# A change to a kernel

A Trainium2 kernel in raw Bass. Each change is traced through the code before it is run; then its result is given, and at the end why.

## The inputs

From the reference program:

~~~python
D_MODEL = 1024
BATCH = 1
SEQ = 1024
DEPTH = 2
DEC_BATCH = 8
DEC_SEQ = 4
PAST_LEN = 4096
PAGE_SIZE = 128
N_MIXERS = 2
HEAD_DIM = 64
A_HEADS = 12
A_KV_HEADS = 4
A_GROUP = A_HEADS // A_KV_HEADS
WINDOW = 128
BLOCK = 128
W_BUF = min(WINDOW, PAST_LEN)
B_WIDTH = 768
B_GROUPS = 4
B_GROUP_DIM = B_WIDTH // B_GROUPS
CHUNK = 128
X_HEADS = 4
X_WIDTH = X_HEADS * HEAD_DIM
N_MEM = 256
D_FF = 2816
CONV_W = 3
N_A = (DEPTH + 1) // 2
N_B = DEPTH // 2
A_Q = A_HEADS * HEAD_DIM
A_KV = A_KV_HEADS * HEAD_DIM
A_IN = A_Q + 2 * A_KV + X_WIDTH
A_OUT = A_Q + X_WIDTH
B_IN = 2 * B_WIDTH + X_WIDTH
B_OUT = B_WIDTH + X_WIDTH
EPS = 1e-6
NEG = -1e30
kernel_name = 'swa_sink_gmlp_chunk_memattn_convffn_step'
~~~

The reference program's inputs, by name, type and shape:

~~~text
x_prompt: float32 [1, 1024, 1024]
x_sample: float32 [8, 4, 1024]
cache_win_k: float32 [1, 8, 128, 4, 64]
cache_win_v: float32 [1, 8, 128, 4, 64]
cache_mem_k: float32 [2, 8, 256, 4, 64]
cache_mem_v: float32 [2, 8, 256, 4, 64]
state_conv: float32 [2, 8, 2, 2816]
mem_prompt: float32 [1, 256, 1024]
norm1_g: float32 [2, 1024]
norm2_g: float32 [2, 1024]
mem_norm_g: float32 [2, 1024]
w_in_a: float32 [1, 1024, 1536]
q_norm_a: float32 [1, 64]
k_norm_a: float32 [1, 64]
sinks_a: float32 [1, 12]
w_out_a: float32 [1, 1024, 1024]
w_in_b: float32 [1, 1024, 1792]
v_norm_b: float32 [1, 768]
w_s_b: float32 [1, 4, 128, 128]
b_s_b: float32 [1, 4, 128]
w_out_b: float32 [1, 1024, 1024]
w_mem_kv: float32 [2, 1024, 512]
xq_norm: float32 [2, 64]
xk_norm: float32 [2, 64]
w_ffn_in: float32 [2, 1024, 5632]
conv_w: float32 [2, 3, 2816]
conv_b: float32 [2, 2816]
w_down: float32 [2, 2816, 1024]
~~~

## The kernel

This version passes the check below. Parts that the changes do not touch are left out, as marked.

~~~python
from contextlib import ExitStack
import concourse.bass as bass
from concourse import mybir
F32 = mybir.dt.float32
F32R = mybir.dt.float32r
ACT = mybir.ActivationFunctionType
ALU = mybir.AluOpType
AX = mybir.AxisListType.X
P = 128
D_MODEL = 1024
KD = D_MODEL // P
SEQ = 1024
DEC_BATCH = 8
DEC_SEQ = 4
TS = DEC_BATCH * DEC_SEQ
T = TS + SEQ
NCH = 3
CH = T // NCH
# ... lines 19 to 40 left out
S_OUTB = S_INB + IN_B
S_FFN[1] = S_OUTB + OUT_U
N_STREAM = S_FFN[1] + FFN_UNITS
SEL_ALL = 10
ALL_ROW = 20
NSEL = 11
N_SSQ = (KD - 1) * NCH
X_PIECES = [0, 0, 3, 6, 9, 12, 16, 20, 24]
RING = 4
KEYS_S = BLOCK + TS
def unit_tiles(layer):
    return list(range(IN_A)) if layer == 0 else [12, 13, *range(6, 12), *range(6)]
def stat_tiles(layer):
# ... lines 54 to 61 stand in the diff
    return s_i, q % NCH, 6 + q % 2, parts[q - 2] if q >= 2 else None, for_tiles
def piece(w, e):
    return (e % NCH, e // NCH) if w == 0 else (e // KD, e % KD)
def piece_index(w, c, k):
    return NCH * k + c if w == 0 else KD * c + k
def item_pairs(layer):
    out = [("mem", p, 2 * b) for p in range(2) for b in range(NB // 2)]
    if layer == 0:
        out += [("swa", q, 2 * b) for q in range(6) for b in range(NB // 2)]
    return out
# ... lines 72 to 78 stand in the diff
ACT_STEPS = ({1: "window exp", 2: "memory exp", 3: "window turn", 4: "new turn", 5: "memory turn",
              6: "window values", 7: "memory values"},
             {1: "memory exp", 3: "memory turn", 4: "memory values"})
DVE_STEPS = ({0: "window top", 1: "memory top", 2: "window sums", 3: "memory sums", 8: "first outputs",
              9: "last outputs"},
             {0: "memory top", 2: "memory sums", 5: "last outputs"})
POOL_STEPS = ({2: "window norm", 3: "memory norm"}, {2: "memory norm"})
CUT_ORDER = ([6, 7, 0, 1, 2, 3, 4, 5], [0, 1, 2, 3, 4, 5, 6, 7])
def step_of(steps, layer, it):
    return steps[layer].get(it - SAMPLE_AT[layer])
def mem_tile(layer, p):
    return (8 if layer == 0 else 12) + p
def out_tile(layer, k):
    return k if k < 6 else mem_tile(layer, k - 6)
def hybrid_step(nc, d, o, slopes):
    ctx = ExitStack()
    with ctx:
# ... lines 96 to 111 left out
        ident = put("ident", [P, P])
        sel = put("sel", [P, NSEL, 32])
        gain = put("gain", [P, 6, KD])
        hgain = put("hgain", [P, 6])
        qgain = put("qgain", [P, 3])
# ... lines 117 to 159 left out
        sel_t = put("sel_t", [3 * 32, NSEL, P])
# ... lines 161 to 172 left out
        k_tok = put("k_tok", [TS, 256])
        sp_new = put("sp_new", [TS, 3, P])
# ... lines 175 to 180 left out
        ws4 = put("ws4", [TS, 4, TS])
        bb = put("bb", [P, 6, P])
        bb4 = put("bb4", [P, 6, TS])
# ... lines 184 to 211 left out
        rstd = put("rstd", [96, CH])
# ... lines 213 to 216 left out
        ps = ctx.enter_context(nc.psum_tensor("ps", [P, 8, 512], F32))
# ... lines 218 to 243 left out
        mem_sqd, mem_sum, mem_st, mem_root, mem_rs, mem_bc = (sem(f"mem_{n}") for n in
            ("squared", "summed", "stat", "root", "rstd", "spread"))
# ... lines 246 to 250 left out
        mx = []
        gate_names = ("gate_in", "masked", "gate_turned", "gate_taken", "gate_mixed", "gate_biased", "gate_mult",
                      "gelud")
        for l in range(2):
            names = ("z_sq", "z_stat", "z_root", "z_rstd", "z_spread", "z_normed", "turned", "turned_taken",
# ... lines 256 to 260 left out
            mx.append({n: sem(f"{n}{l}") for n in names if l == 1 or n not in gate_names})
# ... lines 262 to 268 left out
        CONST_LOADS = [("ident", ident), ("sel", sel), ("gain", gain), ("hgain", hgain), ("vgain", vgain),
# ... lines 270 to 274 left out
        def _(sp):
# ... lines 276 to 284 left out
            m = mx[0]
# ... lines 286 to 294 left out
            sp.wait_ge(m["z_normed"], 30)
            sp.dma_start(o["win_k_p"], z[:, 6:8, T - BLOCK:T]).then_inc(outs, 16)
            sp.wait_ge(m["turned_taken"], 6)
            for b in range(DEC_BATCH):
                rows = slice(DEC_SEQ * b, DEC_SEQ * (b + 1))
                sp.dma_start(o["win_k_s"][b, BLOCK - DEC_SEQ:BLOCK], k_tok[rows, :]).then_inc(outs, 16)
# ... lines 301 to 303 left out
            sp.dma_start(s_mk[1][:, :, :, :], d["s_mk"][1]).then_inc(mx[1]["caches"], 16)
            sp.dma_start(s_mv[1][:, :, :, :], d["s_mv"][1]).then_inc(mx[1]["caches"], 16)
            stream((S_OUTB + 2) // 2, N_STREAM // 2)
        @block.gpsimd
        def _(pool):
# ... lines 309 to 352 left out
            for l in range(2):
                m = mx[l]
# ... lines 355 to 358 left out
                def make_bias(ij):
                    i, j = ij // 3, ij % 3
                    for half in range(2):
                        pool.tensor_scalar(bias[:, ij % 2, half, :], nd_p[:, :], float(slopes[6 * i + 3 * half + j]),
                                           1.0, ALU.mult, ALU.mult).then_inc(m["bias_made"], 1)
                def normalise(n):
                    kind, q, b = item(l, n)
                    w0 = BLOCK if kind == "swa" and b == 0 else 0
                    pool.wait_ge(m["recip"], n + 1)
                    for half in range(2):
                        v = se[:, n % RING, half, w0:256]
                        ins = pool.tensor_scalar(v, v, st[:, n % 4, 2, half:half + 1], 1.0, ALU.mult, ALU.mult)
                    ins.then_inc(m["normed"], 1)
                def sample_step(step):
                    if step == "window norm":
                        pool.wait_ge(m["s_recip"], 2)
                        for j in range(3):
                            v = s_p[:, j, 0:KEYS_S]
                            ins = pool.tensor_scalar(v, v, ss[:, 5, j:j + 1], 1.0, ALU.mult, ALU.mult)
                        ins.then_inc(m["s_normed"], 1)
                    if step == "memory norm":
                        pool.wait_ge(m["s_recip"], 3 if l == 0 else 1)
                        v = s_p[:, 3, :]
                        pool.tensor_scalar(v, v, ss[:, 5, 3:4], 1.0, ALU.mult, ALU.mult).then_inc(m["s_normed"], 1)
                if l == 0:
                    pool.wait_ge(m["z_normed"], 30)
                    make_bias(0)
                    make_bias(1)
                pool.memset(sp_pad[:, :, :], 0.0).then_inc(m["ppad_zeroed"], 1)
                for it, (kind, q, b) in enumerate(item_pairs(l)):
                    normalise(2 * it)
                    normalise(2 * it + 1)
                    if kind == "swa" and b == 0 and 1 <= q < 5:
                        pool.wait_ge(m["ready"], 2 * it)
                        make_bias(q + 1)
                    sample_step(step_of(POOL_STEPS, l, it))
                if l == 0:
                    low_out_and_add(1, S_OUTA, S_FFN[0])
                    low_ffn(0)
                    low_pairs(S_INB, 1)
                    add_squares(2, range(N_SSQ))
                    low_pairs(S_INB + 2, IN_B // 2 - 1)
                    mg = mx[1]
                    pool.wait_ge(mg["gate_in"], 16 * 4)
                    pool.affine_select(out=ws_t[:, :, :], in_=ws_t[:, :, :], compare_op=ALU.is_ge, fill=0.0, base=0,
                                       pattern=[[0, 4], [1, P]], channel_multiplier=-1).then_inc(mg["masked"], 1)
                    pool.affine_select(out=ws4[:, :, :], in_=ws4[:, :, :], compare_op=ALU.is_ge, fill=0.0, base=0,
                                       pattern=[[0, 4], [1, TS]], channel_multiplier=-1).then_inc(mg["masked"], 1)
# ... lines 407 to 411 left out
        def _(pe):
            def products(out, hi_w, lo_w, hi_x, lo_x, ks, first=True, last=True, landed=None):
                ins = None
                for n, k in enumerate(ks):
                    if landed is not None:
# ... lines 417 to 422 left out
            def unit(n, r, slot, w=None, early=None, after=None, cut=None):
                pe.wait_ge(prepped, n + 1)
                for c in range(NCH):
                    pe.wait_ge(freed[slot], 3 * r + c - 2)
                    if early is not None:
                        early(c)
                    t0 = c * CH
                    landed = None if w is None else \
                        (lambda k: pe.wait_ge(h_ready, KD * NCH * w + piece_index(w, c, k) + 1))
                    products(ps[:, 3 * slot + c, 0:CH],
                             lambda k: w_hi[:, slot, k * P:(k + 1) * P], lambda k: w_lo[:, slot, k * P:(k + 1) * P],
                             lambda k: h_hi[:, k, t0:t0 + CH], lambda k: h_lo[:, k, t0:t0 + CH],
                             range(KD) if cut is None else CUT_ORDER[cut],
                             landed=landed if cut is None else
                             (lambda k: pe.wait_ge(mx[cut]["o_done"], KD * c + CUT_ORDER[cut].index(k) + 1))) \
                        .then_inc(proj, 1)
                    if after is not None:
# ... lines 440 to 446 left out
            def norm_spread(w, c):
# ... lines 448 to 450 left out
                pe.matmul(ps[:, 6 + c % 2, 0:CH], sel_t[32 * c:32 * c + 32, SEL_ALL, :], rstd[32 * c:32 * c + 32, :],
                          start=True, stop=True).then_inc(spread, 1)
            def first_units(w, n, r, early=None):
# ... lines 454 to 461 left out
                unit(n + 1, r, 1, early=early, after=after)
            pe.wait_ge(consts, 16 * NCONST)
            for r in range(N_MEMU):
# ... lines 465 to 476 left out
                if r == 1:
                    pe.wait_ge(mem_rs, 1)
                    pe.wait_ge(consts2, 16)
                    pe.matmul(ps[:, 7, 0:N_MEM], sel_t[0:32, SEL_ALL, :], mem_rstd[:, :], start=True, stop=True) \
                        .then_inc(mem_bc, 1)
            def memory_step(u):
# ... lines 483 to 488 left out
                if u in (3, 4):
# ... lines 490 to 492 left out
                    for t in range(2 * (u - 3), 2 * (u - 3) + 2):
                        pe.matmul(ps[:, 7, (t % 2) * N_MEM:(t % 2 + 1) * N_MEM], sel_t[0:32, t, :], mem_rstd[:, :],
                                  start=True, stop=True).then_inc(mem_bc, 1)
                if u in (5, 6):
# ... lines 497 to 501 left out
                    for kc in range(2):
                        for t in range(2):
                            mm = pe.transpose(ps[:, 7, (kc * 2 + t) * P:(kc * 2 + t + 1) * P],
                                              mv_t[:, 2 * l + t, kc * P:(kc + 1) * P], ident[:, :])
# ... lines 506 to 508 left out
                pe.wait_ge(m["z_sq"], idx + 1)
                zs = z_sq if l == 0 else z_sq1
                for c in range(NCH):
                    mm = pe.matmul(ps[32 * c:32 * c + 32, 6, 0:CH], sel[:, sel_of(l, t), :],
                                   zs[:, idx % 2, c * CH:(c + 1) * CH], start=(idx == 0),
                                   stop=(idx == len(tiles) - 1), skip_group_check=True)
                mm.then_inc(m["z_stat"], 1)
            def sample_step(l, step):
                m = mx[l]
                def in_groups(out, stationary, moving, first, last, skip=False):
                    for par in range(2):
                        for c in range(4):
                            b = 2 * c + par
                            mm = pe.matmul(out[32 * c:32 * c + 32], stationary[:, 32 * b:32 * b + 32], moving(b),
# ... lines 523 to 528 stand in the diff
                    for j in range(3):
                        out = ps[:, 7, j * KEYS_S:(j + 1) * KEYS_S]
                        for i in range(2):
                            mm = in_groups(out, q_pad[:, j, i, :], lambda b: s_k[:, i, b, :], i == 0, i == 1)
                    mm.then_inc(m["s_scores"], 1)
                if step == "memory scores":
                    if l == 0:
                        pe.wait_ge(m["qpad_filled"], 2)
                        pe.wait_ge(m["s_biased"], 3)
                    else:
                        pe.wait_ge(m["qpad_filled"], 1)
                        pe.wait_ge(m["caches"], 16 * 2)
                    for i in range(2):
                        mm = in_groups(ps[:, 7, 0:N_MEM], q_pad[:, 0, i, :], lambda b: s_mk[l][:, i, b, :], i == 0, i == 1)
                    mm.then_inc(m["s_scores"], 1)
                if step == "window turn":
                    pe.wait_ge(m["s_normed"], 1)
                    pe.wait_ge(m["s_exped"], 2)
                    for j in range(3):
                        mm = pe.transpose(ps[:, 7, j * P:(j + 1) * P], s_p[:, j, 0:P], ident[:, :])
                    mm.then_inc(m["s_turned"], 1)
                if step == "new turn":
                    pe.wait_ge(m["s_turned_taken"], 1)
                    for j in range(3):
                        mm = pe.transpose(ps[0:TS, 7, j * P:(j + 1) * P], s_p[:, j, P:KEYS_S], ident[:, :])
                    mm.then_inc(m["s_turned"], 1)
                if step == "memory turn":
# ... lines 556 to 560 left out
                    for kc in range(2):
                        mm = pe.transpose(ps[:, 7, kc * P:(kc + 1) * P], s_p[:, 3, kc * P:(kc + 1) * P], ident[:, :])
                    mm.then_inc(m["s_turned"], 1)
                def window_values(j, at):
                    out = ps[:, 7, at:at + 256]
                    pe.matmul(out, sp_new[:, j, :], v_tok[0:TS, NB, :], start=True, stop=False, skip_group_check=True)
# ... lines 567 to 582 left out
                if step == "first outputs":
                    pe.wait_ge(m["s_o_taken"], 2)
                    for t in range(4):
                        mm = pe.transpose(ps[:, 7, t * P:(t + 1) * P], s_p[:, t % 3, (t // 3) * P:(t // 3 + 1) * P],
                                          ident[:, :])
                    mm.then_inc(m["s_o_turned"], 1)
                if step == "last outputs":
                    if l == 0:
                        pe.wait_ge(m["s_pv_taken"], 1)
                        for t in range(4, 6):
                            pe.transpose(ps[:, 7, (t - 4) * P:(t - 3) * P], s_p[:, t % 3, P:2 * P], ident[:, :])
                    else:
                        pe.wait_ge(m["s_o_taken"], 1)
                    for t in range(6, 8):
# ... lines 597 to 602 stand in the diff
                se, pt = (s_exp, p_t) if l == 0 else (s_exp1, p_t1)
                M = len(pairs)
                def scores(n):
                    kind, q, b = item(l, n)
                    if n >= 2:
                        pe.wait_ge(m["ready"] if item(l, n - 2)[0] == "swa" else m["exped"], n - 1)
                    q0 = TS + b * BLOCK
                    for half in range(2):
                        rows = slice(64 * half, 64 * half + 64)
                        out = ps[:, 2 * (n % 2) + half]
                        if kind == "swa":
                            w0 = BLOCK if b == 0 else 0
                            keys = z[rows, 6 + q // 3, q0 - BLOCK + w0:q0 + BLOCK]
# ... lines 616 to 621 left out
                def turn(n):
# ... lines 623 to 626 left out
                    for kc in range(1 if kind == "swa" and b == 0 else 0, 2):
                        for half in range(2):
                            at = (kc * 2 + half) * P
                            mm = pe.transpose(ps[:, 4 + n % 2, at:at + P], se[:, n % RING, half, kc * P:(kc + 1) * P],
                                              ident[:, :])
                    mm.then_inc(m["pturned"], 1)
                def values(n):
                    kind, q, b = item(l, n)
                    pe.wait_ge(m["pturned_taken"], n + 1)
                    if n % 2 == 0 and n >= 2:
                        pe.wait_ge(m["o_taken"], n // 2)
                    kc0 = 1 if kind == "swa" and b == 0 else 0
                    for kc in range(kc0, 2):
                        for half in range(2):
                            if kind == "swa":
                                g = 2 * (q // 3) + half
                                vals = v_tok[:, b - 1 + kc, g * HD:(g + 1) * HD]
                            else:
                                vals = mem_v[:, l, kc, (2 * q + half) * HD:(2 * q + half + 1) * HD]
                            at = (kc * 2 + half) * P
                            o0 = (n % 2) * P
                            mm = pe.matmul(ps[64 * half:64 * half + 64, 6, o0:o0 + P], vals, pt[:, n % 2, at:at + P],
# ... lines 649 to 662 stand in the diff
                    sample_step(l, step_of(PE_STEPS, l, it))
            def gate():
                m = mx[1]
                tiles = [("s", 0)] + [("p", b) for b in range(NB)]
                pe.wait_ge(m["masked"], 2)
                for n in range(NB + 2):
                    if n < NB + 1:
                        kind, b = tiles[n]
                        w = TS if kind == "s" else BLOCK
                        t0 = 0 if kind == "s" else TS + b * BLOCK
                        if n >= 1:
                            pe.wait_ge(m["gate_taken"], n)
                        out = banks(0, 2, 768)
                        for t in range(6):
                            mm = pe.transpose(out[0:w, t * P:(t + 1) * P], z[:, 6 + t, t0:t0 + w], ident[:, :])
                        mm.then_inc(m["gate_turned"], 1)
                    if n >= 1:
                        q = n - 1
                        kind, b = tiles[q]
                        w = TS if kind == "s" else BLOCK
# ... lines 683 to 699 left out
            for l in range(2):
                m = mx[l]
# ... lines 702 to 704 left out
                for u in range(2, nu):
                    def after(c):
                        q = NCH * (u - (IN_B - 3)) + c
                        s_i, _, bank, need, _ = spread_b(q)
                        pe.wait_ge(m["z_rstd"], 1)
                        if need is not None:
                            pe.wait_ge(m["z_normed"], need)
                        pe.matmul(ps[:, bank, 0:CH], sel_t[32 * c:32 * c + 32, s_i, :], rstd[32 * c:32 * c + 32, :],
                                  start=True, stop=True).then_inc(m["z_spread"], 1)
# ... lines 714 to 717 left out
                        memory_step(u)
                if l == 0:
                    for q in range(5):
                        if q == 0:
                            pe.wait_ge(freed[0], 3 * ((R_INA + IN_A) // 2))
                            pe.wait_ge(freed[1], 3 * ((R_INA + IN_A) // 2))
                        if q >= 2:
                            pe.wait_ge(m["turned_taken"], q - 1)
                        bank = 7 if q % 2 == 0 else 0
                        for b in ([2 * q, 2 * q + 1] if q < 4 else [8]):
                            w, t0 = (BLOCK, TS + b * BLOCK) if b < 8 else (TS, 0)
                            for t in range(2):
                                at = ((b % 2) * 2 + t) * P
# ... lines 731 to 754 stand in the diff
                s0, r0 = (S_OUTA, R_OUTA) if l == 0 else (S_OUTB, R_OUTB)
                for s in range(2):
                    unit(s0 + s, r0 // 2, s, cut=l if s == 0 else None)
                with pe.Fori(1, OUT_U // 2) as i:
                    for s in range(2):
                        unit(2 * i + s0 + s, i + r0 // 2, s)
                s0, r0 = S_FFN[l], R_FFN[l]
                first_units(2 * l + 1, s0, r0 // 2)
                def down(n, grp):
                    pe.wait_ge(prepped, n + 2)
                    for q in range(KD * NCH):
                        oo, c = q // NCH, q % NCH
                        if q == 0:
# ... lines 768 to 780 left out
                def group(grp, last, first=False):
# ... lines 782 to 784 left out
                    early = None if first else (lambda c: pe.wait_ge(dn_added, prev - 4 + c))
                    if not first:
                        unit(n, r, 1, early=early)
# ... lines 788 to 797 left out
        def _(act):
            def scopy(out, in_):
                return act.activation(out, in_, ACT.Copy)
# ... lines 801 to 803 left out
            act.dma_start(sel_t[:, :, :], d["sel_t"]).then_inc(consts2, 16)
# ... lines 805 to 807 left out
            def high_of_unit(n, slot, dst, free=None, turn=None):
                act.wait_ge(raw_landed[slot], 16 * (n // 2 + 1 if turn is None else turn))
                if free is not None:
                    act.wait_ge(*free)
                if turn is not None:
                    act.wait_ge(consts, 16 * NCONST)
                scopy(dst, raw[:, slot]).then_inc(hi_cut, 1)
            def high_up(n, r):
                high_of_unit(n, n % 2, w_hi[:, r % 2], (proj, 3 * (r - 1)) if r >= 2 else None)
            def square(w, e):
# ... lines 818 to 823 left out
                else:
                    p = e - NCH
                    if N_SSQ * w + p >= 4:
                        need = N_SSQ * w + p - 3 if p >= 4 else N_SSQ * w
                        act.wait_ge(ssq_added, need)
                    act.activation(sq_ring[:, p % 4], src, ACT.Square).then_inc(squared, 1)
            def norm_root(w, n, r):
# ... lines 831 to 835 left out
                for c in range(NCH):
                    act.wait_ge(spread, NCH * w + c + 1)
                    scopy(rb[:, c * CH:(c + 1) * CH], ps[:, 6 + c % 2, 0:CH]).then_inc(rb_taken, 1)
# ... lines 839 to 857 left out
            for r in range(N_MEMU):
# ... lines 859 to 863 left out
                if r == 0:
                    act.wait_ge(mem_bc, 1)
                    scopy(mem_rb[:, :], ps[:, 7, 0:N_MEM]).then_inc(mem_rbt, 1)
# ... lines 867 to 880 left out
            def memory_step(u):
# ... lines 882 to 885 left out
                if u in (5, 6):
                    l = u - 5
                    act.wait_ge(mem_vt, l + 1)
                    scopy(mem_v[:, l, :, :], ps[:, 7, :].rearrange("p (k f) -> p k f", k=2)).then_inc(mem_vd, 1)
# ... lines 890 to 893 left out
            def sample_step(l, step):
                m = mx[l]
                ss = s_stat if l == 0 else s_stat1
                def spread_batches(at, n, src):
                    dst = sp_pad[:, at:at + n, :].rearrange("p j (c u r) -> p (j c) u r", c=4, u=4)
                    scopy(dst[:, :, 0:4:3, :], src.rearrange("p (q b r) -> p q b r", b=2, r=16)) \
# ... lines 900 to 914 left out
                if step == "new turn":
                    act.wait_ge(m["s_turned"], 2)
                    scopy(sp_new[:, :, :], ps[0:TS, 7, 0:384].rearrange("p (j n) -> p j n", j=3)) \
# ... lines 918 to 922 left out
                if step == "window values":
                    act.wait_ge(m["s_pv"], 1)
                    scopy(s_p[:, 0:2, :].rearrange("p j n -> p (j n)"), ps[:, 7, :]).then_inc(m["s_o_taken"], 1)
                if step == "memory values":
                    act.wait_ge(m["s_pv"], 2 if l == 0 else 1)
                    if l == 0:
                        scopy(s_p[:, 2:4, :].rearrange("p j n -> p (j n)"), ps[:, 7, :]).then_inc(m["s_o_taken"], 1)
                    else:
                        scopy(s_p[:, 3, :], ps[:, 7, 256:512]).then_inc(m["s_o_taken"], 1)
            def prompt_attention(l):
                m = mx[l]
# ... lines 934 to 949 left out
                def take(n):
# ... lines 951 to 955 left out
                    if n >= 2:
                        act.wait_ge(m["pv"], n // 2)
                    scopy(pt[:, n % 2, w0:4 * P], ps[:, 4 + n % 2, w0:4 * P]).then_inc(m["pturned_taken"], 1)
                def cut(e):
                    c, k = e // KD, CUT_ORDER[l][e % KD]
                    if e == 0:
                        act.wait_ge(m["s_pv_taken"], 2 if l == 0 else 1)
                        if l == 1:
                            act.wait_ge(m["gate_mult"], NB + 1)
                    if k >= 6:
                        act.wait_ge(m["o_taken"], 4 * (k - 5))
                    elif l == 0:
                        act.wait_ge(m["o_taken"], 8 + 4 * (k + 1))
# ... lines 969 to 974 stand in the diff
                    if it < M:
                        exps(2 * it)
                        exps(2 * it + 1)
                    sample_step(l, step_of(ACT_STEPS, l, it))
                    if it >= M:
                        for e in range(4 * (it - M), min(4 * (it - M) + 4, 7)):
                            cut(e)
                for e in range(7, KD * NCH):
                    cut(e)
            def ffn(l):
                r0 = R_FFN[l]
                def tap2(f, r, s, wide):
                    ab = a_buf[:, s]
# ... lines 988 to 992 left out
                    act.activation(c_buf[:, s, TS:T], ab[:, 50:50 + SEQ], ACT.Identity, bias=cc[:, 3:4],
                                   scale=cc[:, 2:3])
                    act.activation(c_buf[:, s, 0:TS].rearrange("p (b t) -> p b t", b=DEC_BATCH),
# ... lines 996 to 1001 left out
                def high(f, r, s, dn):
                    for c in range(NCH):
                        act.wait_ge(freed[1], 3 * r + c + 1)
                        if c == 0 and dn is not None:
                            act.wait_ge(dn_done, dn)
                        act.wait_ge(consts, 16 * NCONST)
                        scopy(g_hi[:, s, c * CH:(c + 1) * CH], g_f[:, c * CH:(c + 1) * CH]).then_inc(g_cut[l], 1)
# ... lines 1009 to 1044 left out
            for l in range(2):
                m = mx[l]
# ... lines 1047 to 1066 left out
                        act.activation(zs[:, u % 2, :], z[:, t, :], ACT.Square).then_inc(m["z_sq"], 1)
                    if l == 0:
                        memory_step(u)
                    if u == len(tiles) + 1:
                        act.wait_ge(m["z_stat"], len(tiles))
                        act.activation(root[:, :], ps[0:96, 6, 0:CH], ACT.Sqrt, bias=cols[0:96, 0:1],
                                       scale=cols[0:96, 1 + l:2 + l]).then_inc(m["z_root"], 1)
                if l == 0:
                    for q in range(5):
                        act.wait_ge(m["turned"], q + 1)
                        bank = 7 if q % 2 == 0 else 0
                        if q < 4:
                            scopy(v_tok[:, 2 * q:2 * q + 2, :].rearrange("p b n -> p (b n)"), ps[:, bank, :]) \
# ... lines 1080 to 1087 stand in the diff
                    act.dma_start(o["chunk_p"], z[:, 6:12, T - BLOCK:T]).then_inc(outs, 16)
                    act.dma_start(o["chunk_s"], z[:, 6:12, 0:TS]).then_inc(outs, 16)
                    n_out[0] += 2
                if l == 1:
                    for n in range(NB + 1):
                        w = TS if n == 0 else BLOCK
                        act.wait_ge(m["gate_turned"], n + 1)
                        if n >= 2:
                            act.wait_ge(m["gate_mixed"], n - 1)
                        scopy(vn_tok[0:w, n % 2, :], banks(0, 2, 768)[0:w]).then_inc(m["gate_taken"], 1)
                prompt_attention(l)
                if l == 1:
                    act.wait_ge(conv_done[0], NF)
# ... lines 1101 to 1139 left out
        def _(dve):
            TT, TSC, STT = dve.tensor_tensor, dve.tensor_scalar, dve.scalar_tensor_tensor
            dve.wait_ge(consts, 16 * NCONST)
            TSC(nsink_p[:, :], sink_p[:, :], -1.0, None, ALU.mult).then_inc(neg, 1)
            TSC(nsink_s[:, :], sink_s[:, :], -1.0, None, ALU.mult).then_inc(neg, 1)
            TSC(qgain[:, 0:1], hgain[:, 0:1], HD ** -0.5, None, ALU.mult).then_inc(neg, 1)
            TSC(qgain[:, 1:3], hgain[:, 2:4], HD ** -0.5, None, ALU.mult).then_inc(neg, 1)
            dve.wait_ge(neg, 4)
            def low_of_h(w, e):
# ... lines 1149 to 1152 left out
                STT(out=h_lo[:, k, cs], in0=x[:, k, cs], scalar=gain[:, g_i, k:k + 1], in1=h_hi[:, k, cs].bitcast(F32),
                    op0=ALU.mult, op1=ALU.subtract).then_inc(h_ready, 1)
            def norm_rstd(w):
                dve.wait_ge(rooted, w + 1)
                dve.reciprocal(rstd[:, :], root[:, :]).then_inc(recip, 1)
            for l in range(2):
                for k in range(KD):
                    dve.wait_ge(mem_hc, KD * l + k + 1)
                    STT(out=hm_lo[l][:, k, :], in0=mem_x[:, k, :], scalar=gain[:, 4 + l, k:k + 1],
                        in1=hm_hi[l][:, k, :].bitcast(F32), op0=ALU.mult, op1=ALU.subtract).then_inc(mem_hr, 1)
# ... lines 1163 to 1176 left out
            for r in range(N_MEMU):
# ... lines 1178 to 1180 left out
                TT(dst[:, 2 * l + q % 2, :], ps[:, 3 * (r % 2), 0:N_MEM], mem_rb[:, :], ALU.mult) \
# ... lines 1182 to 1186 left out
            def memory_step(u):
# ... lines 1188 to 1190 left out
                if u in (3, 4):
                    dve.wait_ge(mem_bc, 2 * (u - 3) + 3)
                    for t in range(2 * (u - 3), 2 * (u - 3) + 2):
                        STT(out=mem_k[:, t, :], in0=mk_raw[:, t, :], scalar=hgain[:, 4 + t // 2:5 + t // 2],
                            in1=ps[:, 7, (t % 2) * N_MEM:(t % 2 + 1) * N_MEM], op0=ALU.mult, op1=ALU.mult) \
                            .then_inc(mem_kn, 1)
            def fill(l, pad, tile):
                m = mx[l]
                qv = q_pad[:, pad].rearrange("p i (c u r) -> p i c u r", c=4, u=4)
                for i in range(2):
                    for half in range(2):
                        rows = slice(64 * half, 64 * half + 64)
                        at = (2 * i + half) * DEC_SEQ
                        ins = dve.tensor_copy(qv[rows, i, :, 0:4:3, at:at + DEC_SEQ],
                                              z[rows, tile(i), 0:TS].rearrange("p (c b t) -> p c b t", c=4, b=2))
                return ins
            def sample_step(l, step):
                m = mx[l]
                ss = s_stat if l == 0 else s_stat1
                if step == "window top":
                    dve.wait_ge(m["s_scores"], 1)
                    for j in range(3):
                        ins = STT(out=s_p[:, j, 0:KEYS_S], in0=nd_s[:, :], scalar=cols[:, 3 + j:4 + j],
                                  in1=ps[:, 7, j * KEYS_S:(j + 1) * KEYS_S], op0=ALU.mult, op1=ALU.add)
# ... lines 1215 to 1235 left out
                def outputs(tiles):
                    out = ps[:, 7, :].rearrange("p (t b r) -> p t b r", t=4, b=DEC_BATCH)
                    for t in tiles:
                        i = t // 3 if t < 6 else t - 6
                        for half in range(2):
                            rows = slice(64 * half, 64 * half + 64)
                            at = (2 * i + half) * DEC_SEQ
                            ins = dve.tensor_copy(z[rows, out_tile(l, t), 0:TS].rearrange("p (b t) -> p b t", b=DEC_BATCH),
                                                  out[rows, t % 4, :, at:at + DEC_SEQ])
                    ins.then_inc(m["s_pv_taken"], 1)
                if step == "first outputs":
                    dve.wait_ge(m["s_o_turned"], 1)
                    outputs(range(4))
# ... lines 1249 to 1260 stand in the diff
                    ins.then_inc(m["s_keys"], 1)
                    dve.wait_ge(m["qpad_zeroed"], 1)
# ... lines 1263 to 1269 stand in the diff
                    kind, q, b = item(l, n)
                    s4 = n % 4
                    if n >= 4:
                        dve.wait_ge(m["normed"], n - 3)
                    if kind == "swa":
                        i, j = q // 3, q % 3
                        if n >= 2:
                            dve.wait_ge(m["exped"], n - 1)
                        if b < 2:
                            dve.tensor_copy(s_raw[:, n % 2, :, 256:257],
                                            nsink_p[:, 6 * i + j:6 * i + j + 4:3].rearrange("p (h o) -> p h o", o=1)) \
                                .then_inc(m["sink_put"], 1)
                        if b == 0:
# ... lines 1283 to 1301 left out
                def out(p):
                    kind, q, b = pairs[p]
                    t0 = TS + b * BLOCK
                    dve.wait_ge(m["pv"], p + 1)
                    dve.tensor_copy(z[:, q if kind == "swa" else mem_tile(l, q), t0:t0 + 2 * BLOCK],
                                    ps[:, 6, 0:2 * BLOCK]).then_inc(m["o_taken"], 1)
                def low(e):
                    c, k = e // KD, CUT_ORDER[l][e % KD]
                    cs = slice(c * CH, (c + 1) * CH)
                    dve.wait_ge(m["o_cut"], e + 1)
                    TT(h_lo[:, k, cs], z[:, out_tile(l, k), cs], h_hi[:, k, cs].bitcast(F32), ALU.subtract) \
                        .then_inc(m["o_done"], 1)
                for it in range(M + 3):
                    if 1 <= it <= M:
# ... lines 1316 to 1327 stand in the diff
                            low(e)
                for e in range(7, KD * NCH):
                    low(e)
            def ffn(l):
                r0 = R_FFN[l]
                h = r0 // 2
                v = lambda ap: ap.rearrange("p (b t) -> p b t", b=DEC_BATCH)
                def pieces(f, r, s):
                    ab = a_buf[:, s]
                    cs, cp = c_buf[:, s, 0:TS], c_buf[:, s, TS:T]
                    cc = conv_c[:, l, bass.ds(f, 1), :].rearrange("p o c -> p (o c)")
                    def tap(j, where, s_, val):
                        def run():
                            dve.wait_ge(s_, val)
                            if where == "p":
                                ins = STT(out=cp, in0=ab[:, 48 + j:48 + j + SEQ], scalar=cc[:, j:j + 1], in1=cp,
                                          op0=ALU.mult, op1=ALU.add)
                            else:
                                ins = STT(out=v(cs), in0=v(ab[:, 0:48])[:, :, j:j + DEC_SEQ], scalar=cc[:, j:j + 1],
                                          in1=v(cs), op0=ALU.mult, op1=ALU.add)
# ... lines 1348 to 1369 left out
                def take(f, r, s, wide):
                    ab = a_buf[:, s]
                    for c in range(NCH):
# ... lines 1373 to 1375 left out
                        if c == 0:
                            dve.wait_ge(consts, 16 * NCONST)
                            TT(v(ab[:, 0:48])[:, :, 2:6], v(ps[:, 0, 0:TS]), v(rb[:, 0:TS]), ALU.mult)
                            ins = TT(ab[:, 50:50 + CH - TS], ps[:, 0, TS:CH], rb[:, TS:CH], ALU.mult)
                        else:
                            at = 50 + c * CH - TS
                            ins = TT(ab[:, at:at + CH], ps[:, c, 0:CH], rb[:, c * CH:(c + 1) * CH], ALU.mult)
                        ins.then_inc(freed[0], 1)
                def scale(f, s):
                    dve.wait_ge(silued[l], f + 1)
                    dve.wait_ge(consts, 16 * NCONST)
                    TT(c_buf[:, s], c_buf[:, s], rb[:, :], ALU.mult).then_inc(c_scaled[l], 1)
                def gated(f, r, s, c):
# ... lines 1389 to 1392 left out
                    TT(g_f[:, c * CH:(c + 1) * CH], c_buf[:, s, c * CH:(c + 1) * CH], ps[:, 3 + c, 0:CH],
                       ALU.mult).then_inc(freed[1], 1)
# ... lines 1395 to 1437 left out
            for l in range(2):
                m = mx[l]
# ... lines 1440 to 1442 left out
                for u in range(nu):
# ... lines 1444 to 1446 left out
                    for c in range(NCH):
# ... lines 1448 to 1451 left out
                        TT(z[:, unit_tiles(l)[u], cs], ps[:, 3 * (u % 2) + c, 0:CH], rb[:, cs], ALU.mult) \
                            .then_inc(freed[u % 2], 1)
                        if l == 1 and u >= IN_B - 3:
                            q = NCH * (u - (IN_B - 3)) + c
                            _, _, bank, _, for_tiles = spread_b(q)
                            dve.wait_ge(m["z_spread"], q + 1)
                            for t in for_tiles:
                                zz = z[:, t, cs]
                                g_c = vgain[:, t - 6:t - 5] if t < 12 else qgain[:, 2:3]
                                STT(out=zz, in0=zz, scalar=g_c, in1=ps[:, bank, 0:CH], op0=ALU.mult,
                                    op1=ALU.mult).then_inc(m["z_normed"], 1)
                    if l == 1 and u == IN_B - 4:
                        dve.wait_ge(m["z_root"], 1)
                        dve.reciprocal(rstd[:, :], root[:, :]).then_inc(m["z_rstd"], 1)
                    if l == 0:
                        memory_step(u)
# ... lines 1468 to 1481 stand in the diff
                    for q in range(NB + 1):
                        w, t0 = (TS, 0) if q == 0 else (BLOCK, TS + (q - 1) * BLOCK)
                        mv = mixed[:, q % 2, :].rearrange("p (t n) -> p t n", t=6)[:, :, 0:w]
                        dve.wait_ge(m["gate_mixed"], q + 1)
                        if q >= 2:
                            dve.wait_ge(m["gate_mult"], q - 1)
                        src = banks(2 + 2 * (q % 2), 2, 768).rearrange("p (t n) -> p t n", t=6)[:, :, 0:w]
                        TT(mv, src, (bb4 if q == 0 else bb)[:, :, :], ALU.add).then_inc(m["gate_biased"], 1)
                        dve.wait_ge(m["gate_biased"], q + 1)
                        zz = z[:, 0:6, t0:t0 + w]
                        TT(zz, mv, zz, ALU.mult).then_inc(m["gate_mult"], 1)
                prompt_attention(l)
                r0 = R_OUTA if l == 0 else R_OUTB
# ... lines 1495 to 1515 left out
def kernel(**inputs):
# ... lines 1517 to 1551 left out
    tokens = np.concatenate([a["x_sample"].reshape(TS, D_MODEL), a["x_prompt"].reshape(SEQ, D_MODEL)])
# ... lines 1553 to 1555 left out
    hgain = np.stack([twice(v) for v in (a["q_norm_a"][0], a["k_norm_a"][0], a["xq_norm"][0], a["xq_norm"][1],
# ... lines 1557 to 1573 left out
    sel_t = np.tile(sel.transpose(2, 1, 0), (3, 1, 1))
# ... lines 1575 to 1584 left out
    ws4 = np.zeros((TS, 4, TS), f4)
# ... lines 1586 to 1590 left out
    arrays = {
# ... lines 1592 to 1594 left out
        "ident": np.eye(P, dtype=f4), "sel": sel, "sel_t": sel_t, "gain": gain, "hgain": hgain,
# ... lines 1596 to 1614 left out
    out_shapes = {
        "y": (P, KD, T), "win_k_s": (DEC_BATCH, BLOCK, 256), "win_v_s": (DEC_BATCH, BLOCK, 256),
        "win_k_p": (P, 2, BLOCK), "win_v_p": (P, 2, BLOCK), "chunk_p": (P, 6, BLOCK), "chunk_s": (P, 6, TS),
# ... lines 1618 to 1629 left out
    outs = (
        y[TS:].reshape(1, SEQ, D_MODEL), y[:TS].reshape(DEC_BATCH, DEC_SEQ, D_MODEL),
# ... lines 1632 to 1640 left out
~~~

## The check

Each version is built for the chip and then run in the instruction-level simulator with its race detector on. The run must end, and the outputs must be finite and agree with the reference within bounds. A version can fail by a data race, a semaphore race, a deadlock, NaN or inf, wrong values, a read of memory that it has not written, or a refusal by the build. The simulator fills memory that was never written with NaN and refuses most reads of bytes that still belong to an earlier tile.

## Change 1, to the kernel above

~~~diff
--- before.py
+++ after.py
@@ -54,8 +54,11 @@
     return list(range(10)) if layer == 0 else unit_tiles(1)[0:8]
 def sel_of(layer, t):
     return t if layer == 0 else SEL_ALL if t < 12 else t - 12
+SPREAD_TILES = [8, 9, 6, 7, 0, 1, 2, 3, 4, 5]
+N_EARLY = 6
 def spreads_a():
-    return [(q // NCH, q % NCH, 1 + q % 5, q - 4 if q >= 5 else None) for q in range(30)]
+    early = [(SPREAD_TILES[q // NCH], q % NCH, 1 + q % 5, q - 4 if q >= 5 else None) for q in range(N_EARLY)]
+    return early + [(SPREAD_TILES[q // NCH], q % NCH, 7, q if q > N_EARLY else N_EARLY) for q in range(N_EARLY, 30)]
 def spread_b(q):
     parts = [6 * (i + 1) if i < NCH else 18 + i - NCH + 1 for i in range(9)]
     s_i, for_tiles = (SEL_ALL, list(range(6, 12))) if q < NCH else (q // NCH - 1, [11 + q // NCH])
@@ -72,7 +75,7 @@
 def item(layer, n):
     kind, q, b = item_pairs(layer)[n // 2]
     return kind, q, b + n % 2
-SAMPLE_AT = (4, 0)
+SAMPLE_AT = (10, 0)
 PE_STEPS = ({0: "window scores", 1: "memory scores", 3: "window turn", 4: "new turn", 5: "memory turn",
              6: "window values", 7: "memory values", 8: "first outputs", 9: "last outputs"},
             {0: "memory scores", 3: "memory turn", 4: "memory values", 5: "last outputs"})
@@ -523,6 +526,7 @@
                                            start=first and par == 0, stop=last and par == 1, skip_group_check=skip)
                     return mm
                 if step == "window scores":
+                    pe.wait_ge(m["turned_taken"], 6)
                     pe.wait_ge(m["qpad_filled"], 1)
                     pe.wait_ge(m["caches"], 16 * 5)
                     pe.wait_ge(m["s_keys"], 1)
@@ -597,6 +601,22 @@
                         mm = pe.transpose(ps[:, 7, (t - 4) * P:(t - 3) * P], s_p[:, 3, (t - 6) * P:(t - 5) * P],
                                           ident[:, :])
                     mm.then_inc(m["s_o_turned"], 1)
+            def spread_a(q):
+                m = mx[0]
+                s_i, c, bank, need = spreads_a()[q]
+                pe.wait_ge(m["z_rstd"], 1)
+                if q == N_EARLY:
+                    pe.wait_ge(m["turned_taken"], 5)
+                if need is not None:
+                    pe.wait_ge(m["z_normed"], need)
+                pe.matmul(ps[:, bank, 0:CH], sel_t[32 * c:32 * c + 32, s_i, :], rstd[32 * c:32 * c + 32, :],
+                          start=True, stop=True).then_inc(m["z_spread"], 1)
+            def turn_new_keys():
+                m = mx[0]
+                pe.wait_ge(m["z_normed"], 30)
+                for t in range(2):
+                    mm = pe.transpose(ps[0:TS, 7, t * P:(t + 1) * P], z[:, 6 + t, 0:TS], ident[:, :])
+                mm.then_inc(m["turned"], 1)
             def prompt_attention(l):
                 m = mx[l]
                 pairs = item_pairs(l)
@@ -649,14 +669,25 @@
                                            start=(kc == kc0), stop=(kc == 1))
                     if n % 2 == 1:
                         mm.then_inc(m["pv"], 1)
+                if l == 0:
+                    pe.wait_ge(m["z_normed"], N_EARLY)
                 for it in range(M + 2):
+                    late = N_EARLY + 3 * it if l == 0 and it < 8 else None
+                    if l == 0 and it == 8:
+                        turn_new_keys()
                     if it < M:
                         scores(2 * it)
+                    if late is not None:
+                        spread_a(late)
                     if it >= 2:
                         turn(2 * (it - 2))
                         turn(2 * (it - 2) + 1)
+                    if late is not None:
+                        spread_a(late + 1)
                     if it < M:
                         scores(2 * it + 1)
+                    if late is not None:
+                        spread_a(late + 2)
                     if it >= 2:
                         values(2 * (it - 2))
                         values(2 * (it - 2) + 1)
@@ -731,24 +762,13 @@
                                 mm = pe.transpose(ps[0:w, bank, at:at + P], z[:, 10 + t, t0:t0 + w], ident[:, :])
                         mm.then_inc(m["turned"], 1)
                 if l == 0:
-                    pe.wait_ge(m["z_rstd"], 1)
-                    for s_i, c, bank, need in spreads_a():
-                        if need is not None:
-                            pe.wait_ge(m["z_normed"], need)
-                        pe.matmul(ps[:, bank, 0:CH], sel_t[32 * c:32 * c + 32, s_i, :], rstd[32 * c:32 * c + 32, :],
-                                  start=True, stop=True).then_inc(m["z_spread"], 1)
+                    for q in range(N_EARLY):
+                        spread_a(q)
                 else:
                     pe.wait_ge(freed[0], 3 * ((R_INB + IN_B) // 2))
                     pe.wait_ge(freed[1], 3 * ((R_INB + IN_B) // 2))
                     pe.wait_ge(m["z_normed"], 24)
                     gate()
-                if l == 0:
-                    pe.wait_ge(m["z_normed"], 30)
-                    pe.wait_ge(m["turned_taken"], 5)
-                    for t in range(2):
-                        mm = pe.transpose(ps[0:TS, 7, t * P:(t + 1) * P], z[:, 6 + t, 0:TS], ident[:, :])
-                    mm.then_inc(m["turned"], 1)
-                    pe.wait_ge(m["turned_taken"], 6)
                 if l == 1:
                     pe.wait_ge(m["gate_biased"], NB + 1)
                 prompt_attention(l)
@@ -969,6 +989,9 @@
                     cs = slice(c * CH, (c + 1) * CH)
                     scopy(h_hi[:, k, cs], z[:, out_tile(l, k), cs]).then_inc(m["o_cut"], 1)
                 for it in range(M + 2):
+                    if l == 0 and it == 8:
+                        act.wait_ge(m["turned"], 6)
+                        scopy(k_tok[:, :], ps[0:TS, 7, 0:256]).then_inc(m["turned_taken"], 1)
                     if it >= 2:
                         take(2 * (it - 2))
                         take(2 * (it - 2) + 1)
@@ -1080,8 +1103,6 @@
                                 .then_inc(m["turned_taken"], 1)
                         else:
                             scopy(v_tok[0:TS, NB, :], ps[0:TS, bank, 0:256]).then_inc(m["turned_taken"], 1)
-                    act.wait_ge(m["turned"], 6)
-                    scopy(k_tok[:, :], ps[0:TS, 7, 0:256]).then_inc(m["turned_taken"], 1)
                     n_out[0] += 2 * DEC_BATCH + 1
                 else:
                     act.wait_ge(m["z_normed"], 24)
@@ -1249,12 +1270,20 @@
                 if step == "last outputs":
                     dve.wait_ge(m["s_o_turned"], 2 if l == 0 else 1)
                     outputs(range(4, 8) if l == 0 else range(6, 8))
+            def normalise_a(q):
+                t, c, bank, _ = spreads_a()[q]
+                g_c = qgain[:, 0:1] if t < 6 else hgain[:, 1:2] if t < 8 else qgain[:, 1:2]
+                dve.wait_ge(mx[0]["z_spread"], q + 1)
+                zz = z[:, t, c * CH:(c + 1) * CH]
+                STT(out=zz, in0=zz, scalar=g_c, in1=ps[:, bank, 0:CH], op0=ALU.mult, op1=ALU.mult) \
+                    .then_inc(mx[0]["z_normed"], 1)
             def prompt_attention(l):
                 m = mx[l]
                 pairs = item_pairs(l)
                 st = stat if l == 0 else stat1
                 M = len(pairs)
-                if l == 0:
+                def window_queries():
+                    dve.wait_ge(m["z_normed"], 30)
                     for i in range(2):
                         ins = dve.tensor_copy(s_k[:, i, :, BLOCK:KEYS_S],
                                               z[:, 6 + i, 0:TS][:, None, :].to_broadcast([P, DEC_BATCH, TS]))
@@ -1263,7 +1292,7 @@
                     for j in range(3):
                         ins = fill(0, j, lambda i: 3 * i + j)
                     ins.then_inc(m["qpad_filled"], 1)
-                else:
+                if l == 1:
                     dve.wait_ge(m["qpad_zeroed"], 1)
                     fill(1, 0, lambda i: 12 + i).then_inc(m["qpad_filled"], 1)
                 def top(n):
@@ -1316,12 +1345,21 @@
                         scale(2 * it - 2)
                     if it >= 3:
                         out(it - 3)
+                    if l == 0 and it == 9:
+                        window_queries()
+                    late = N_EARLY + 3 * it if l == 0 and it < 8 else None
                     if it < M:
                         top(2 * it)
+                    if late is not None:
+                        normalise_a(late)
                     if 1 <= it <= M:
                         scale(2 * it - 1)
+                    if late is not None:
+                        normalise_a(late + 1)
                     if it < M:
                         top(2 * it + 1)
+                    if late is not None:
+                        normalise_a(late + 2)
                     sample_step(l, step_of(DVE_STEPS, l, it))
                     if it >= M:
                         for e in range(4 * (it - M), min(4 * (it - M) + 4, 7)):
@@ -1468,14 +1506,10 @@
                 if l == 0:
                     dve.wait_ge(m["z_root"], 1)
                     dve.reciprocal(rstd[:, :], root[:, :]).then_inc(m["z_rstd"], 1)
-                    for q in range(30):
-                        t, c = q // NCH, q % NCH
-                        g_c = qgain[:, 0:1] if t < 6 else hgain[:, 1:2] if t < 8 else qgain[:, 1:2]
-                        dve.wait_ge(m["z_spread"], q + 1)
-                        zz = z[:, t, c * CH:(c + 1) * CH]
-                        STT(out=zz, in0=zz, scalar=g_c, in1=ps[:, 1 + q % 5, 0:CH], op0=ALU.mult, op1=ALU.mult) \
-                            .then_inc(m["z_normed"], 1)
-                dve.wait_ge(m["z_normed"], 30 if l == 0 else 24)
+                    for q in range(N_EARLY):
+                        normalise_a(q)
+                else:
+                    dve.wait_ge(m["z_normed"], 24)
                 if l == 1:
                     dve.wait_ge(m["gate_in"], 16 * 4)
                     dve.wait_ge(m["gelud"], 12)
~~~

### Trace

1. The diff, hunk by hunk.
- Helpers: `SPREAD_TILES`, `N_EARLY = 6`, and a new `spreads_a()`. Early q 0..5 use banks 1..5 and then 1; late q 6..29 use bank 7.
- `SAMPLE_AT` goes from (4, 0) to (10, 0), so layer 0 sample steps run at it 10..19.
- PE "window scores" gains a wait on `turned_taken` 6.
- PE gains `spread_a` (reads `sel_t`, `rstd`; increments `z_spread`) and `turn_new_keys` (bank 7, increments `turned`).
- PE `prompt_attention`: waits `z_normed` 6, issues three late spreads per it for it 0..7, and turns the new keys at it 8.
- PE main: only six spreads are issued before attention, and the waits on `z_normed` 30 and `turned_taken` 5 and 6 go.
- ACT: the `k_tok` copy moves to it 8 of `prompt_attention`.
- DVE: adds `normalise_a`, moves `window_queries` to it 9, interleaves three late normalisations per it, and keeps six early ones.
- No hunk touches the gpsimd block or the sync block.

2. Spread indices. Layer 0 has two memory heads pairs times NB/2 = 4, so pairs 0..7 are "mem" and 8..31 are "swa"; M = 32. Late q = 6 + 3*it gives 6,7,8 at it 0, 15,16,17 at it 3, and 27,28,29 at it 7. With the six early ones, that is 30 in all. Tiles: q 0..5 are tiles 8 and 9, q 6..11 are tiles 6 and 7, q 12..29 are tiles 0..5. Memory scores at it 0..7 read tiles 8 and 9, covered by `pe.wait_ge(m["z_normed"], N_EARLY)`. Window scores start at it 8. Their PE position follows `turn_new_keys()`, which waits `z_normed` 30. The gains in `normalise_a` still go by tile number t. Closed.

3. Bank 7 among the late spreads. spread q waits `z_normed` >= q, so the read of bank 7 by `normalise_a(q-1)` has finished. For q = 6 the wait is 6, plus `turned_taken` 5, which covers the last v transpose (q = 4) in bank 7. At it 8 the new keys overwrite bank 7 after `z_normed` 30. Sample scores at it 10 wait `turned_taken` 6. Closed for bank 7.

4. Does bank 0 keep its guard? The v transposes use `bank = 7 if q % 2 == 0 else 0`, so q = 3 fills bank 0 and ACT reads it before `turned_taken` 4. PE has waited only `turned_taken` 3 (before q = 4). Then `scores(0)` writes `ps[:, 2 * (n % 2) + half]`, banks 0 and 1, ahead of `spread_a(6)` with its wait on 5. `z_normed` 6 follows from `z_rstd`, whose ACT source `z_root` precedes the v copies in ACT's queue, so it says nothing about the fourth copy. On the printed lines nothing orders ACT's read of bank 0 with the matmul of scores(0). The end of `scores` (616-621) is left out. This stands as a possible bank race; in time the copy has six spread and normalise rounds in which to finish. The Trainium skill's PSUM page asks for a semaphore guard by bank and quadrant.

5. PE and DVE interleave, leaving gpsimd aside. At it 0 PE issues scores(0), spread 6, spread 7 (needs `z_normed` 7), scores(1), spread 8 (needs 8). DVE runs top(0), normalise 6, normalise 7, top(1), normalise 8. normalise 7 needs spread 7, which needs normalise 6, already earlier on DVE. top(1) needs scores(1), which follows spread 7 only. No cycle between these two. After it 1, `z_normed` is 6 + 6 = 12.

6. What does gpsimd do meanwhile? Its layer 0 code is unchanged:
`pool.wait_ge(m["z_normed"], 30)`, then `make_bias(0)`, `make_bias(1)`, the memset of `sp_pad`, and only then the loop with `normalise(2 * it)`.
`m["normed"]` is incremented only in `normalise`, so `normed` stays 0 until `z_normed` reaches 30. Before the change all 30 increments came before `prompt_attention`, so the wait was satisfied without attention work. Now 24 of them lie inside its its 0..7.

7. Does anything in its 0..7 need `normed`? DVE at it = 2 runs in this order: scale(2), then no out (it >= 3 fails), then `top(4)`, then `normalise_a(12)`. In `top`: `if n >= 4: dve.wait_ge(m["normed"], n - 3)`. For n = 4 this waits `normed` >= 1. At that point DVE has executed normalise_a(0) to normalise_a(11), so `z_normed` = 12 at most. gpsimd waits for 30 and cannot run normalise(0). DVE waits for normalise(0) and cannot run normalise_a(12). This is a closed cycle of two engines.

8. Can another increment break it? `m["z_normed"]` of layer 0 is `mx[0]["z_normed"]`, incremented at layer 0 only by `normalise_a`; the other printed site is guarded by `l == 1` and belongs to `mx[1]`. Queue order on VectorE is strict FIFO by the Trainium skill's TensorE page, so normalise_a(12) cannot pass the blocked top(4). gpsimd's wait likewise sits ahead of its loop. The cycle holds whatever the timing.

9. Other engines at that moment. PE at it 2 issues scores(4); spread_a(12) needs `z_normed` 12, which is met; then turn(0) needs probabilities that gpsimd has to scale (its waits at 623-626 are left out, but they cannot help DVE). ACT at it 2 waits in take(0) or in exps(4). sync waits `z_normed` 30 for `win_k_p`, an additional victim, not a cause.

10. The rest, briefly. The `k_tok` copy: PE turns at it 8, ACT waits `turned` 6 at its own it 8, and the sync DMA waits `turned_taken` 6; consistent. `window_queries` at it 9 precedes the DVE "window top" at it 10. `s_keys` and `qpad_filled` are awaited by PE at it 10. The last sample step is at it 19, below M = 32, and the cut waits on `s_pv_taken` 2 come after. These close.

11. Weighing. Two faults are found. The bank 0 access in step 4 is possible and depends on lines not printed in `scores`. The cycle of steps 6 to 8 is certain on every schedule: gpsimd at `z_normed` 30 with a count of 12, DVE at `normed` 1 with a count of 0. The forecast is a deadlock at it 2 of layer 0 attention, with an unordered bank 0 access as the runner-up.

Verdict before the run: it deadlocks (chance of passing: 2 in 100).

### Result

The version failed with a data race.

~~~text
PsumBankConflict: PSUM bank conflict (core 0): PE WRITE(ps) and the earlier Activation READ(ps) both use PSUM bank 0, partitions 0-31, and nothing orders them: the earlier instruction is Activation instruction #136 and engine PE is only synchronized with Activation instructions through #135.
Prior Instruction I-8865 : ACT Activation wait:S[turned0]>=4 out=[dt.float32@v_tok_91_set+1536:[[2304, 128], [1, 512]]] in=[dt.float32@ps_set:[[4096, 128], [1, 512]], 0, 1, 0] func=ActivationFunctionType.Copy  update:S[turned_taken0]++1
Current Instruction I-2141 :  PE Matmult wait:S[z_normed0]>=6 out=[dt.float32@ps_set:[[4096, 128], [1, 256]]] in=[dt.float32@mem_k_67_set:[[1024, 64], [1, 256]], dt.float32@z_90_set+8480:[[14784, 64], [1, 128]]] start_tensor_calc=True stop_tensor_calc=True tile_size=(64, 128) tile_position=(0, 0) 
~~~

## Trying a fix

Step 4 found this race: PE instruction I-2141, the `scores(0)` matmul, waits only `z_normed0` 6, while Activation I-8865 (#136) still reads bank 0 for `turned_taken0` 4; PE is synchronized only through #135. Steps 6 to 8 found a second fault, the gpsimd cycle, which this message does not reach. Both need mending.

~~~diff
--- before.py
+++ after.py
@@ -384,10 +384,12 @@
                         v = s_p[:, 3, :]
                         pool.tensor_scalar(v, v, ss[:, 5, 3:4], 1.0, ALU.mult, ALU.mult).then_inc(m["s_normed"], 1)
-                if l == 0:
-                    pool.wait_ge(m["z_normed"], 30)
-                    make_bias(0)
-                    make_bias(1)
-                pool.memset(sp_pad[:, :, :], 0.0).then_inc(m["ppad_zeroed"], 1)
+                if l == 1:
+                    pool.memset(sp_pad[:, :, :], 0.0).then_inc(m["ppad_zeroed"], 1)
                 for it, (kind, q, b) in enumerate(item_pairs(l)):
+                    if l == 0 and it == 7:
+                        pool.wait_ge(m["z_normed"], 30)
+                        make_bias(0)
+                        make_bias(1)
+                        pool.memset(sp_pad[:, :, :], 0.0).then_inc(m["ppad_zeroed"], 1)
                     normalise(2 * it)
                     normalise(2 * it + 1)
@@ -672,4 +674,5 @@
                 if l == 0:
                     pe.wait_ge(m["z_normed"], N_EARLY)
+                    pe.wait_ge(m["turned_taken"], 4)
                 for it in range(M + 2):
                     late = N_EARLY + 3 * it if l == 0 and it < 8 else None
~~~

The wait on `turned_taken` 4 orders the last bank 0 copy before `scores(0)`. Pool now finishes `normalise(13)` before it waits for 30; VectorE through it 7 needs only `normed` 12, so `normalise_a(29)` completes. Both biases then precede `normalise(14)`, in time for `top(16)`, and `sp_pad` stays behind its old wait. The remaining risk is a left-out line that relied on the old order, such as memory shared with a buffer used in its 0 to 7. Chance of passing: 77 in 100.

The patched version passed the check.

The run confirms that both edits together pass the check; neither was tested alone, and the version was not run on a chip. `pe.wait_ge(m["turned_taken"], 4)` cures the bank 0 race. The gpsimd edit removes the cycle traced in steps 6 to 8, which no run reported. Given up are the overlap of `scores(0)` with the fourth copy, and the start of the first biases and the layer 0 `sp_pad` memset before gpsimd's first `normalise` calls.

## Why change 1 failed

The rule is in the message and in the Trainium skill's PSUM page: TensorE writing and ScalarE reading one bank and quadrant together raises an error and spoils the read. The passing kernel was protected by PE's waits on `turned_taken` 5 and 6 ahead of `prompt_attention`. A chip could be harmed whenever the two overlap, or when the write lands before the read; how often that happens was not measured.

The trace in hindsight. Step 4 had the exact pair, but called it "a possible bank race" and argued that "in time the copy has six spread and normalise rounds in which to finish". That assumed elapsed time counts. The detector asks only whether something orders the two accesses, and the printed waits stop at `turned_taken` 3, so the report does not depend on timing. The left-out lines of `scores`, on which step 11 made the race depend, could have held another wait; the message shows that nothing there orders the pair.

Step 11 then put the cycle first as certain. `scores(0)` is issued at it 0, while DVE's `if n >= 4` wait blocks only at it 2, at `top(4)`, so the race is met first.

The deadlock of steps 6 to 8 was not reported by any run. Its arithmetic recounts correctly: `z_normed` is 12, while gpsimd waits for 30. The patched version does not have it. The gpsimd wait now stands at it 7, after `normed` can reach 14, and DVE's `top(15)` needs only 12.

To carry over. When PSUM work is moved ahead of a wait that guarded a whole phase, list every bank that each moved access touches and find what orders it after the other engines' earlier accesses to that bank and quadrant. An unordered pair counts as a fault however much time seems to lie between. Of two faults, the run reports the one that execution reaches first.
